# A change to a kernel

A Trainium2 kernel in Tile for eight cores. Each change is traced through the code before it is run; then its result is given, and at the end why.

## The inputs

From the reference program:

~~~python
D_MODEL = 1024
BATCH = 1
SEQ = 2048
DEPTH = 1
N_MIXERS = 4
N_HEADS = 16
HEAD_DIM = D_MODEL // N_HEADS
D_FF = ((8 * D_MODEL // 3 + 127) // 128) * 128
SHORT_CONV_K = 3
CONFORMER_K = 31
FFN_CONV_K = 3
FOX_Q_BLOCK = 128
MOBA_BLOCK = 256
MOBA_TOPK = 3
MOBA_Q_CHUNK = 64
ALIBI_MAX_EXP = 8.0
RMS_EPS = 1e-6
LN_EPS = 1e-5
NEG_INF = -1e30
kernel_name = 'hybrid_interleaved_conv_fox_moba_block'
_drawn_inputs = setup_float32
def setup_float32(seed: int = 0) -> dict:
    key = jax.random.key(0)
    ks = iter(jax.random.split(key, 40))
    f32 = jnp.float32
    D = D_MODEL
    def w(shape, fan_in, mult=1.0):
        return jax.random.normal(next(ks), shape, f32) * (mult * fan_in ** -0.5)
    def gain(shape):
        return 1.0 + 0.02 * jax.random.normal(next(ks), shape, f32)
    def bias(shape):
        return 0.02 * jax.random.normal(next(ks), shape, f32)
    n_a, n_b, n_c, n_d = [len(range(m, DEPTH, N_MIXERS)) for m in range(N_MIXERS)]
    return {
        'x': jax.random.normal(next(ks), (BATCH, SEQ, D), f32),
        'c': jax.random.normal(next(ks), (BATCH, D), f32),
        'ln_mix_g': gain((DEPTH, D)),
        'ln_ffn_g': gain((DEPTH, D)),
        'ada_w': w((DEPTH, D, 6 * D), D, 0.5),
        'ada_b': bias((DEPTH, 6 * D)),
        'ffn_up': w((DEPTH, D, 2 * D_FF), D),
        'ffn_conv': w((DEPTH, FFN_CONV_K, D_FF), FFN_CONV_K),
        'ffn_down': w((DEPTH, D_FF, D), D_FF),
        'sc_in': w((n_a, D, 3 * D), D),
        'sc_conv': w((n_a, SHORT_CONV_K, D), SHORT_CONV_K),
        'sc_out': w((n_a, D, D), D),
        'cf_in': w((n_b, D, 2 * D), D),
        'cf_dw': w((n_b, CONFORMER_K, D), CONFORMER_K),
        'cf_dw_b': bias((n_b, D)),
        'cf_ln_g': gain((n_b, D)),
        'cf_ln_b': bias((n_b, D)),
        'cf_out': w((n_b, D, D), D),
        'fox_in': w((n_c, D, 3 * D + N_HEADS), D),
        'fox_bf': jax.random.uniform(next(ks), (n_c, N_HEADS), f32, 1.0, 4.0),
        'fox_qn': gain((n_c, HEAD_DIM)),
        'fox_kn': gain((n_c, HEAD_DIM)),
        'fox_out': w((n_c, D, D), D),
        'moba_in': w((n_d, D, 3 * D), D),
        'moba_qn': gain((n_d, HEAD_DIM)),
        'moba_kn': gain((n_d, HEAD_DIM)),
        'moba_out': w((n_d, D, D), D),
    }
def setup_float32(seed=0):
    import zlib
    import numpy as np
    out = dict(_drawn_inputs(seed))
    spreads = {}
    factors = {'ln_mix_g': 4.511, 'ln_ffn_g': 39.138}
    for name, (base, spread) in spreads.items():
        noise = np.random.default_rng([zlib.crc32(name.encode()), seed]).standard_normal(out[name].shape)
        drawn = base * np.exp(spread * noise) if base else spread * noise
        out[name] = jnp.asarray(drawn.astype(out[name].dtype))
    for name, factor in factors.items():
        out[name] = (out[name] * factor).astype(out[name].dtype)
    return out
def setup_inputs():
    return {k: jnp.asarray(v).astype(jnp.bfloat16) for k, v in setup_float32(0).items()}
~~~

## The kernel

This version passes the check below.

~~~python
import concourse.bass as bass
import concourse.tile as tile
from concourse import mybir
from concourse.libnrt import PhysicalAddress
from concourse.masks import make_identity
from concourse.replica_groups import get_dma_mask_from_physical, logical_to_physical_core_id
BF = mybir.dt.bfloat16
F32 = mybir.dt.float32
ACT = mybir.ActivationFunctionType
ALU = mybir.AluOpType
D = 1024
DFF = 2816
NJ = DFF // 128
RMS_EPS = 1e-6
GROUPS = [list(range(8))]
PIECES = ((0, 0, 512), (0, 512, 512), (1, 0, 256), (1, 256, 256), (1, 512, 256), (1, 768, 128), (1, 896, 128))
def input_shard_spec():
    return {}
def kernel(tc, ins, outs):
    nc = tc.nc
    x = ins["x"][0]
    out = outs[0][0]
    with (
        tc.sbuf_pool(name="cst", bufs=1) as cst,
        tc.sbuf_pool(name="wk", bufs=1) as wk,
        tc.sbuf_pool(name="tmp", bufs=3) as tmp,
        tc.sbuf_pool(name="wpool", bufs=1) as wp,
        tc.psum_pool(name="psum", bufs=8) as pp,
        tc.manual_schedule(engines={mybir.EngineType.PE, mybir.EngineType.SP}),
    ):
        def psum(dt=F32):
            return pp.tile([128, 512 if dt == F32 else 1024], dt, name="ps", tag="ps")
        def after(load, inst):
            tc.add_manual_dep(
                load.ins, inst.ins.name,
                mybir.DependencyInfo(mybir.DependencyClass.Sync, mybir.DependencyReason.DATA),
                reason="leave the DMA engines to the exchange",
            )
        def to_all(cc, sem, dst, src):
            for arm in tc.SwitchCoreId([mybir.EngineType.Pool], n=128):
                rank = arm.logical % 8
                me = logical_to_physical_core_id(arm.logical)
                peers = [logical_to_physical_core_id(arm.logical - rank + r) for r in range(8)]
                masks = [get_dma_mask_from_physical(me, p) if p != me else 0xFFFF for p in peers]
                free, engines = set(range(16)), {}
                for p, m in sorted(zip(peers, masks), key=lambda pm: bin(pm[1]).count("1")):
                    pick = sorted(e for e in free if m >> e & 1)[:2]
                    free -= set(pick)
                    engines[p] = sum(1 << e for e in pick)
                send = []
                for p in peers:
                    to = PhysicalAddress.from_phys(p)
                    send.append(
                        bass.RemoteDMATransfer(
                            dma_engine_mask=engines[p], src=src,
                            dst=bass.Dst(dst(rank), rid=to.rid, pnc=to.pnc, write_sem=sem.sem),
                        )
                    )
                cc.remote_dma_fused(send)
        c_sb = cst.tile([128, 8], BF, name="c_sb")
        ada1 = cst.tile([128, 8, 256], BF, name="ada1")
        xin = [wk.tile([128, D], BF, name=f"x{t}", tag="e2k", bufs=6) for t in range(2)]
        xh = wk.tile([32, 128], BF, name="xh")
        rows = cst.tile([98, 128], BF, name="rows")
        b1 = cst.tile([2, 128], BF, name="b1")
        b2 = cst.tile([4, 128], BF, name="b2")
        lnm = cst.tile([8, 128], BF, name="lnm")
        ada_w = ins["ada_w"][0].rearrange("(p j) n -> p j n", j=8)
        sc_in = ins["sc_in"][0].rearrange("(k p) n -> p k n", p=128)
        off = {"b": 0, "c": D, "x": 2 * D}
        win = {}
        def load_in(typ, half, q=None, ks=(0, 8)):
            if (typ, half) not in win:
                win[typ, half] = wp.tile([128, 8, 512], BF, name="wbig", tag="wbig", bufs=6)
            o, n = (0, 512) if q is None else (q * 256, 256)
            c0 = off[typ] + half * 512 + o
            k0, k1 = ks
            return nc.sync.dma_start(
                out=win[typ, half][:, k0:k1, o : o + n], in_=sc_in[:, k0:k1, c0 : c0 + n]
            )
        for arm in tc.SwitchCoreId([mybir.EngineType.SP], n=128):
            rank = arm.logical % 8
            r0, c0 = rank * 256, rank * 256
            nc.sync.dma_start(out=ada1[:, 0:6], in_=ada_w[:, 0:6, c0 : c0 + 256])
            nc.sync.dma_start(out=c_sb[:], in_=ins["c"][0].rearrange("(p j) -> p j", j=8))
            nc.sync.dma_start(out=ada1[:, 6:8], in_=ada_w[:, 6:8, c0 : c0 + 256])
            nc.sync.dma_start(out=b1[:], in_=ins["ada_b"][0][c0 : c0 + 256].rearrange("(r c) -> r c", c=128))
            h0 = (r0 + 2044) % 2048
            nc.sync.dma_start(out=xh[:], in_=x[h0 : h0 + 4, :].rearrange("t (k p) -> (t k) p", p=128))
            nc.sync.dma_start(out=xin[1][:], in_=x[r0 + 128 : r0 + 256, :])
            nc.sync.dma_start(out=xin[0][:, 0:576], in_=x[r0 : r0 + 128, 0:576])
            nc.sync.dma_start(out=xin[0][:, 576:1024], in_=x[r0 : r0 + 128, 576:1024])
            nc.sync.dma_start(out=lnm[:], in_=ins["ln_mix_g"][0].rearrange("(k p) -> k p", p=128))
            load_in("c", 0, 0, (0, 6))
        pid = nc.vector.partition_id()
        nc.sync.dma_start(out=rows[0:24], in_=ins["sc_conv"][0].rearrange("t (k p) -> (t k) p", p=128))
        nc.sync.dma_start(out=rows[24:32], in_=ins["ln_ffn_g"][0].rearrange("(k p) -> k p", p=128))
        nc.sync.dma_start(out=rows[32:98], in_=ins["ffn_conv"][0].rearrange("t (k p) -> (t k) p", p=128))
        m1 = cst.tile([16, 128], F32, name="m1")
        m2 = cst.tile([32, 128], BF, name="m2")
        xT = wk.tile([128, 8, 272], BF, name="xT")[:, :, 12:272]
        hT = wk.tile([128, 8, 272], BF, name="hT")[:, :, 12:272]
        with tc.collective(replica_groups=GROUPS, shared_outs=[m1[:], m2[:]], sems=2) as cc:
            with tc.manual_schedule(
                engines={mybir.EngineType.DVE, mybir.EngineType.Activation, mybir.EngineType.Pool}
            ):
                warm = cst.tile([128, 256], BF, name="warm")
                nc.vector.memset(warm[:], 0.0)
                ident = cst.tile([128, 128], BF, name="ident")
                make_identity(nc, ident[:])
                identf = cst.tile([128, 128], F32, name="identf")
                ones = cst.tile([128, 128], BF, name="ones")
                nc.vector.memset(ones[:], 1.0 / D)
                mhalf = cst.tile([128, 4], F32, name="mhalf")
                nc.vector.memset(mhalf[:], -0.5)
                maskt = cst.tile([128, 8], F32, name="maskt")
                nc.vector.memset(maskt[:], 1.0)
                nc.vector.memset(maskt[:, 0:1], 0.0)
                mask = cst.tile([128, 1], F32, name="mask")
                nc.vector.tensor_copy(identf[:], ident[:])
                nc.vector.tensor_copy(mask[:], maskt[:, bass.ds(pid, 1)])
                cs = cst.tile([128, 8], BF, name="cs")
                nc.scalar.activation(cs[:], warm[:, 0:8], ACT.Silu)
                nc.scalar.activation(cs[:], c_sb[:], ACT.Silu)
                ps_w, misc = psum(), psum()
                ps_n = [psum() for _ in range(4)]
                def keep_warm(n, cols=256):
                    for _ in range(n):
                        nc.tensor.matmul(
                            ps_w[:, 0:cols], lhsT=warm[:, 0:128], rhs=warm[:, 0:cols], start=True, stop=True
                        )
                def squares(t, n):
                    junk = tmp.tile([128, 768], BF, name="junk", tag="f4")
                    junk2 = tmp.tile([128, 512], BF, name="junk2", tag="ta")
                    ma = wk.tile([128, 1], F32, name=f"ma{t}")
                    mb = wk.tile([128, 1], F32, name=f"mb{t}")
                    nc.scalar.activation(junk[:, 0:n], xin[t][:, 0:n], ACT.Square, scale=1.0 / 32.0, accum_out=ma[:])
                    nc.vector.scalar_tensor_tensor(
                        junk2[:, 0 : 1024 - n], xin[t][:, n:1024], 1.0 / D, xin[t][:, n:1024], ALU.mult, ALU.mult,
                        accum_out=mb[:],
                    )
                    return ma, mb
                def inv_rms(ma, mb, name):
                    ms = wk.tile([128, 1], F32, name=f"ms_{name}")
                    if name == "1":
                        nc.gpsimd.tensor_scalar(ms[:], ma[:], mb[:], RMS_EPS, ALU.add, ALU.add)
                    else:
                        nc.vector.scalar_tensor_tensor(ms[:], ma[:], RMS_EPS, mb[:], ALU.add, ALU.add)
                    r = wk.tile([128, 1], F32, name=f"r_{name}")
                    nc.gpsimd.tensor_tensor(r[:], ms[:], mhalf[:, 0:1], ALU.pow)
                    return r
                def diag(r):
                    n = r.shape[0]
                    dg = wk.tile([n, n], BF, name=f"dg_{r.name}")
                    nc.vector.tensor_scalar(dg[:], ident[0:n, 0:n], r[:], None, ALU.mult)
                    return dg
                def raw(t, ps):
                    for k in range(8):
                        nc.tensor.transpose(
                            ps[:, k * 128 : k * 128 + 128], xin[t][:, k * 128 : (k + 1) * 128], ident[:]
                        )
                def raw_out(t, ps):
                    nc.scalar.activation(
                        xT[:, :, 4 + t * 128 : 132 + t * 128], ps[:].rearrange("p (k t) -> p k t", k=8), ACT.Copy
                    )
                def normed_at(t, k):
                    at = 256 * (k % 4 // 2) + 128 * t
                    return ps_n[2 * (k // 4) + k % 2][:, at : at + 128]
                def normed(t, dg):
                    for k in (0, 2, 1, 3, 4, 6, 5, 7):
                        nc.tensor.matmul(
                            normed_at(t, k),
                            lhsT=xin[t][:, k * 128 : (k + 1) * 128], rhs=dg[:], start=True, stop=True,
                        )
                def halo(c0, rhs):
                    nc.tensor.matmul(misc[:, c0 : c0 + 32], lhsT=xh[:], rhs=rhs, start=True, stop=True)
                    return misc[:, c0 : c0 + 32].rearrange("p (t k) -> p k t", k=8)
                four = wk.tile([32, 4], F32, name="four")
                nc.vector.tensor_reduce(
                    four[:], identf[0:32, 0:32].rearrange("p (t k) -> p t k", k=8), mybir.AxisListType.X, ALU.add
                )
                same = wk.tile([32, 32], F32, name="same")
                nc.vector.tensor_copy(
                    same[:].rearrange("p (t k) -> p t k", k=8), four[:].unsqueeze(2).to_broadcast([32, 4, 8])
                )
                keep_warm(15)
                ps_x = [psum(BF), psum(BF)]
                for h in range(2):
                    for j in range(8):
                        nc.tensor.matmul(
                            ps_n[3][:, h : h + 1], lhsT=ada1[:, j, h * 128 : h * 128 + 128], rhs=cs[:, j : j + 1],
                            start=j == 0, stop=j == 7,
                        )
                m1c = cst.tile([128, 2], BF, name="m1c")
                sqh = wk.tile([32, 1], F32, name="sqh")
                junkh = wk.tile([32, 128], BF, name="junkh")
                nc.vector.scalar_tensor_tensor(junkh[:], xh[:], 1.0 / D, xh[:], ALU.mult, ALU.mult, accum_out=sqh[:])
                nc.vector.tensor_copy(m1c[:], ps_n[3][:, 0:2])
                keep_warm(2, 128)
                nc.tensor.matmul(ps_n[1][0:32, 0:1], lhsT=same[:], rhs=sqh[:], start=True, stop=True)
                nc.tensor.matmul(ps_n[2][0:2, 0:128], lhsT=m1c[:], rhs=ident[:], start=True, stop=True)
                msh = wk.tile([32, 1], F32, name="msh")
                nc.vector.tensor_scalar(msh[:], ps_n[1][0:32, 0:1], RMS_EPS, None, ALU.add)
                m1s = cst.tile([2, 128], F32, name="m1s")
                m1_ready = nc.vector.tensor_tensor(m1s[:], ps_n[2][0:2, 0:128], b1[:], ALU.add)
                rh = wk.tile([32, 1], F32, name="rh")
                nc.gpsimd.tensor_tensor(rh[:], msh[:], mhalf[0:32, 0:1], ALU.pow)
                to_all(cc, cc.sems[0], lambda r: m1[2 * r : 2 * r + 2, :], m1s[:])
                cc.wait_inc(cc.sems[0], 16, acquire=[m1[:]])
                raw(1, ps_x[1])
                sq1 = squares(1, 704)
                xhT = halo(0, ident[0:32, 0:32])
                r1 = inv_rms(*sq1, "1")
                sq0 = squares(0, 576)
                dgh = diag(rh)
                r0 = inv_rms(*sq0, "0")
                raw(0, ps_x[0])
                nc.tensor.matmul(ps_w[:, 16:24], lhsT=lnm[:], rhs=ident[0:8, 0:8], start=True, stop=True)
                nc.tensor.transpose(ps_w[:, 0:16], m1[:], identf[0:16, 0:16])
                xnhp = halo(32, dgh[:])
                nc.scalar.activation(xT[:, :, 0:4], xhT, ACT.Copy)
                xnh = wk.tile([128, 8, 4], F32, name="xnh")
                nc.scalar.activation(xnh[:], xnhp, ACT.Copy)
                gm = cst.tile([128, 8], F32, name="gm")
                nc.vector.tensor_copy(gm[:], ps_w[:, 16:24])
                dg1 = diag(r1)
                normed(1, dg1)
                gs1 = cst.tile([128, 8], F32, name="gs1")
                sh1 = cst.tile([128, 8], F32, name="sh1")
                nc.vector.scalar_tensor_tensor(gs1[:], ps_w[:, 8:16], 1.0, gm[:], ALU.add, ALU.mult)
                nc.vector.tensor_copy(sh1[:], ps_w[:, 0:8])
                dg0 = diag(r0)
                normed(0, dg0)
                def modulated(k):
                    at = 256 * (k % 4 // 2)
                    src = ps_n[2 * (k // 4) + k % 2][:, at : at + 256]
                    dst = hT[:, k, 4:260]
                    if k % 2 == 0:
                        nc.vector.tensor_scalar(dst, src, gs1[:, k : k + 1], sh1[:, k : k + 1], ALU.mult, ALU.add)
                    else:
                        nc.scalar.activation(
                            dst, src, ACT.Identity, bias=sh1[:, k : k + 1], scale=gs1[:, k : k + 1]
                        )
                hh = wk.tile([128, 8, 4], F32, name="hh")
                nc.vector.scalar_tensor_tensor(
                    hh[:], xnh[:], mask[:], gs1[:].unsqueeze(2).to_broadcast([128, 8, 4]), ALU.mult, ALU.mult
                )
                nc.vector.scalar_tensor_tensor(
                    hT[:, :, 0:4], sh1[:].unsqueeze(2).to_broadcast([128, 8, 4]), mask[:], hh[:], ALU.mult, ALU.add
                )
                for k in range(8):
                    modulated(k)
                for t in range(2):
                    raw_out(t, ps_x[t])
                ones1 = cst.tile([128, 128], F32, name="ones1")
                nc.vector.memset(ones1[:], 1.0)
            after(load_in("c", 0, 0, (6, 8)), m1_ready)
            load_in("x", 0, 0)
            pid_sp = nc.sync.partition_id()
            nc.sync.dma_start(
                out=b2[:],
                in_=ins["ada_b"][0][bass.ds(pid_sp * 512 + 2048, 512)].rearrange("(r c) -> r c", c=128),
            )
            load_in("c", 0, 1)
            load_in("x", 0, 1)
            ada2 = wp.tile([128, 8, 512], BF, name="ada2", tag="L8", bufs=4, padded_shape=[128, 8, 528])
            for q in range(2):
                load_in("c", 1, q)
                load_in("x", 1, q)
            nc.sync.dma_start(
                out=ada2[:],
                in_=ada_w[:, :, bass.ds(pid_sp * 512 + 2048, 512)],
            )
            load_in("b", 0)
            load_in("b", 1)
            up = ins["ffn_up"][0].rearrange("(k p) n -> p k n", p=128)
            down = ins["ffn_down"][0].rearrange("(k p) n -> p k n", p=128)
            wu = {}
            wd = []
            def load_ffn(qs):
                for q in qs:
                    for typ, o in (("u", 0), ("g", DFF)):
                        w = wp.tile([128, 8, 256], BF, name="wup", tag="wup", bufs=11)
                        nc.sync.dma_start(out=w[:], in_=up[:, :, o + q * 256 : o + q * 256 + 256])
                        wu[typ, q] = w
                    for i in {4: (0,), 5: (1,), 6: (2,), 9: (3,), 10: (4, 5)}.get(q, ()):
                        n = min(4, NJ - 4 * i)
                        w = wp.tile([128, 4, D], BF, name="wbig", tag="wbig", bufs=6)
                        nc.sync.dma_start(out=w[:, :n], in_=down[:, 4 * i : 4 * i + n, :])
                        wd.append(w)
            def mm_in(ps, typ, j, k, a=0, b=260):
                nc.tensor.matmul(
                    ps[:, 0 : b - a], lhsT=win[typ, j // 4][:, k, (j % 4) * 128 : (j % 4) * 128 + 128],
                    rhs=hT[:, k, a:b], start=k == 0, stop=k == 7,
                )
            cv = wp.tile([128, 8, 264], F32, name="cv", tag="L8", bufs=4)[:, :, 0:258]
            def conv_mix(j, pc, px):
                cx = tmp.tile([128, 260], BF, name="cx")
                nc.scalar.activation(cx[:], pc[:, 0:260], ACT.Copy)
                p = tmp.tile([128, 260], F32, name="p", tag="ta")
                nc.vector.tensor_tensor(p[:], px[:, 0:260], cx[:], ALU.mult)
                t1 = tmp.tile([128, 258], F32, name="t1", tag="tb")
                nc.scalar.activation(t1[:], p[:, 2:260], ACT.Copy, scale=cols[:, 16 + j : 17 + j])
                t2 = tmp.tile([128, 258], F32, name="t2", tag="tc")
                nc.vector.scalar_tensor_tensor(t2[:], p[:, 1:259], cols[:, 8 + j : 9 + j], t1[:], ALU.mult, ALU.add)
                nc.vector.scalar_tensor_tensor(cv[:, j, :], p[:, 0:258], cols[:, j : j + 1], t2[:], ALU.mult, ALU.add)
            cols = cst.tile([128, 98], F32, name="cols")
            grp = {("c", j): psum() for j in (0, 1)}
            for k in range(8):
                for j in (0, 1):
                    mm_in(grp["c", j], "c", j, k)
            grp.update({("x", j): psum() for j in (0, 1)})
            for k in range(8):
                for j in (0, 1):
                    mm_in(grp["x", j], "x", j, k)
            ps_r = psum()
            nc.tensor.matmul(ps_r[:, 0:98], lhsT=rows[:], rhs=ident[0:98, 0:98], start=True, stop=True)
            nc.vector.tensor_copy(cols[:], ps_r[:, 0:98])
            for j in (0, 1):
                conv_mix(j, grp["c", j], grp["x", j])
            for j in range(2, 8):
                pc, px = psum(), psum()
                for k in range(8):
                    mm_in(pc, "c", j, k)
                if j == 6:
                    ps_m2 = psum()
                    for b in range(4):
                        for i in range(8):
                            nc.tensor.matmul(
                                ps_m2[:, b : b + 1], lhsT=ada2[:, i, b * 128 : b * 128 + 128], rhs=cs[:, i : i + 1],
                                start=i == 0, stop=i == 7,
                            )
                    m2c = cst.tile([128, 4], BF, name="m2c")
                    nc.vector.tensor_copy(m2c[:], ps_m2[:, 0:4])
                for k in range(8):
                    mm_in(px, "x", j, k)
                conv_mix(j, pc, px)
                if j == 7:
                    ps_t2 = psum(BF)
                    nc.tensor.transpose(ps_t2[0:4, 0:128], m2c[:], ident[:])
                    m2s = cst.tile([4, 128], BF, name="m2s")
                    m2_ready = nc.vector.tensor_tensor(m2s[:], ps_t2[0:4, 0:128], b2[:], ALU.add)
                    to_all(cc, cc.sems[1], lambda r: m2[4 * r : 4 * r + 4, :], m2s[:])
                    cc.wait_inc(cc.sems[1], 16, acquire=[m2[:]])
                    wout = []
                    sc_out = ins["sc_out"][0].rearrange("(k p) n -> p k n", p=128)
                    for half in range(2):
                        w = wp.tile([128, 8, 512], BF, name=f"wout{half}", tag="L8", bufs=4)
                        for o in (0, 256):
                            c0 = half * 512 + o
                            ld = nc.sync.dma_start(out=w[:, :, o : o + 256], in_=sc_out[:, :, c0 : c0 + 256])
                            if c0 == 0:
                                after(ld, m2_ready)
                        wout.append(w)
                    load_ffn(range(8))
        gat = wk.tile([128, 8, 272], BF, name="gat")[:, :, 14:272]
        spans = ((0, 130), (130, 258))
        def b_block(h, j):
            a, b = spans[h]
            pb = psum()
            for k in range(8):
                mm_in(pb, "b", j, k, a + 2, b + 2)
            nc.vector.tensor_tensor(gat[:, j, a:b], pb[:, 0 : b - a], cv[:, j, a:b], ALU.mult)
        for j in range(8):
            b_block(0, j)
        for j in range(2):
            b_block(1, j)
        ps_c2 = psum(BF)
        nc.tensor.transpose(ps_c2[:, 0:32], m2[:], ident[0:32, 0:32])
        mod2 = cst.tile([128, 32], F32, name="mod2")
        nc.vector.tensor_copy(mod2[:], ps_c2[:, 0:32])
        gs2 = cst.tile([128, 8], F32, name="gs2")
        nc.vector.scalar_tensor_tensor(gs2[:], mod2[:, 16:24], 1.0, cols[:, 24:32], ALU.add, ALU.mult)
        sh2 = mod2[:, 8:16]
        row2 = nc.dram_tensor("row2", [8, 128], BF)
        nc.gpsimd.dma_start(out=row2[:], in_=m2[24:32, :])
        gt2 = wk.tile([128, D], BF, name="gt2", tag="e2k", bufs=6)
        nc.gpsimd.dma_start(out=gt2[:], in_=row2[:].rearrange("r c -> (r c)").unsqueeze(0).to_broadcast([128, D]))
        gt1 = mod2[:, 0:8]
        x1T = wk.tile([128, 8, 272], BF, name="x1T")[:, :, 14:272]
        h2T = wk.tile([128, 8, 272], BF, name="h2T")[:, :, 14:272]
        def out_proj(h, j):
            a, b = spans[h]
            py = psum()
            for k in range(8):
                nc.tensor.matmul(
                    py[:, 0 : b - a], lhsT=wout[j // 4][:, k, (j % 4) * 128 : (j % 4) * 128 + 128],
                    rhs=gat[:, k, a:b], start=k == 0, stop=k == 7,
                )
            nc.vector.scalar_tensor_tensor(
                x1T[:, j, a:b], py[:, 0 : b - a], gt1[:, j : j + 1], xT[:, j, 2 + a : 2 + b], ALU.mult, ALU.add
            )
            sq = tmp.tile([128, 130], BF, name="sq", bufs=10)
            nc.scalar.activation(sq[:, 0 : b - a], x1T[:, j, a:b], ACT.Square)
            return sq
        sh2m = cst.tile([128, 8], F32, name="sh2m")
        nc.vector.tensor_scalar(sh2m[:], sh2, mask[:], None, ALU.mult)
        def ssq(h, sqs):
            s0 = 2 if h == 0 else 0
            ps = psum()
            for j in range(8):
                nc.tensor.matmul(ps[:, 0:1], lhsT=sqs[j][:, s0 : s0 + 128], rhs=ones[:, 0:1], start=j == 0, stop=j == 7)
            for j in range(8 if h == 0 else 0):
                nc.tensor.matmul(ps[:, 1:3], lhsT=ones[:], rhs=sqs[j][:, 0:2], start=j == 0, stop=j == 7)
            n = 3 if h == 0 else 1
            ms = wk.tile([128, 4], F32, name=f"n_ms{h}")
            r = wk.tile([128, 4], F32, name=f"n_r{h}")
            nc.vector.tensor_scalar(ms[:, :n], ps[:, :n], RMS_EPS, None, ALU.add)
            nc.gpsimd.tensor_tensor(r[:, 0:1], ms[:, 0:1], mhalf[:, 0:1], ALU.pow)
            diag = wk.tile([128, 128], F32, name=f"diag{h}")
            nc.vector.tensor_scalar(diag[:], identf[:], r[:, 0:1], None, ALU.mult)
            if h == 0:
                rb = wk.tile([128, 2], F32, name="rb")
                nc.gpsimd.tensor_tensor(rb[:], ms[:, 1:3], mhalf[:, 0:2], ALU.pow)
                return diag, rb
            return diag
        def spread(diag, h):
            ps = psum()
            nc.tensor.matmul(ps[:, 0:128], lhsT=ones1[:], rhs=diag[:], start=True, stop=True)
            bs = wk.tile([128, 128], F32, name=f"bs{h}")
            nc.scalar.activation(bs[:], ps[:, 0:128], ACT.Copy)
            return ps, bs
        def before(r):
            u = wk.tile([128, 8, 2], F32, name="u")
            nc.vector.tensor_tensor(
                u[:], x1T[:, :, 0:2], r[:].unsqueeze(1).to_broadcast([128, 8, 2]), ALU.mult
            )
            v = wk.tile([128, 8, 2], F32, name="v")
            nc.vector.scalar_tensor_tensor(
                v[:], u[:], mask[:], gs2[:].unsqueeze(2).to_broadcast([128, 8, 2]), ALU.mult, ALU.mult
            )
            nc.vector.tensor_tensor(
                h2T[:, :, 0:2], v[:], sh2m[:].unsqueeze(2).to_broadcast([128, 8, 2]), ALU.add
            )
        def modulate(h, k, bc):
            a, b = (2, 130) if h == 0 else spans[1]
            t = tmp.tile([128, 128], F32, name="hn", bufs=4)
            if k in ((5, 7) if h == 0 else (1, 3, 5, 7)):
                nc.gpsimd.tensor_tensor(t[:], x1T[:, k, a:b], bc[1][:], ALU.mult)
                if h == 0:
                    nc.scalar.activation(
                        h2T[:, k, a:b], t[:], ACT.Identity, bias=sh2[:, k : k + 1], scale=gs2[:, k : k + 1]
                    )
                else:
                    nc.gpsimd.tensor_scalar(
                        h2T[:, k, a:b], t[:], gs2[:, k : k + 1], sh2[:, k : k + 1], ALU.mult, ALU.add
                    )
            else:
                nc.vector.scalar_tensor_tensor(
                    t[:], x1T[:, k, a:b], gs2[:, k : k + 1], bc[0][:, 0:128], ALU.mult, ALU.mult
                )
                nc.scalar.activation(h2T[:, k, a:b], t[:], ACT.Identity, bias=sh2[:, k : k + 1])
        res = wk.tile([128, 2, D], BF, name="res")
        def x1_nat(k):
            nc.sync.dma_start_transpose(out=res[:, :, k * 128 : k * 128 + 128], in_=x1T[:, k, 2:258])
        act = [wk.tile([128, 256], BF, name=f"act{j}") for j in range(NJ)]
        def mm_u(pu, j, k, a, n):
            q, o = j // 2, (j % 2) * 128
            nc.tensor.matmul(
                pu[:, 0 : n + 2], lhsT=wu["u", q][:, k, o : o + 128], rhs=h2T[:, k, a : a + n + 2],
                start=k == 0, stop=k == 7,
            )
        def mm_g(pg, j, k, a, n):
            q, o = j // 2, (j % 2) * 128
            nc.tensor.matmul(
                pg[:, 0:n], lhsT=wu["g", q][:, k, o : o + 128], rhs=h2T[:, k, a + 2 : a + n + 2],
                start=k == 0, stop=k == 7,
            )
        def glu(j, a, n, pu, pg):
            w = [cols[:, 32 + 22 * i + j : 33 + 22 * i + j] for i in range(3)]
            t1 = tmp.tile([128, 256], F32, name="f1", tag="ta")
            nc.scalar.activation(t1[:, :n], pu[:, 2 : n + 2], ACT.Copy, scale=w[2])
            t2 = tmp.tile([128, 256], F32, name="f2", tag="tb")
            nc.vector.scalar_tensor_tensor(t2[:, :n], pu[:, 1 : n + 1], w[1], t1[:, :n], ALU.mult, ALU.add)
            t3 = tmp.tile([128, 256], F32, name="f3", tag="tc")
            nc.vector.scalar_tensor_tensor(t3[:, :n], pu[:, 0:n], w[0], t2[:, :n], ALU.mult, ALU.add)
            s = tmp.tile([128, 256], F32, name="f4", tag="f4")
            nc.scalar.activation(s[:, :n], t3[:, :n], ACT.Silu)
            nc.vector.tensor_tensor(act[j][:, a : a + n], pg[:, 0:n], s[:, :n], ALU.mult)
        def ffn(j, a, n):
            pu, pg = psum(), psum()
            for k in range(8):
                mm_u(pu, j, k, a, n)
            for k in range(8):
                mm_g(pg, j, k, a, n)
            glu(j, a, n, pu, pg)
        def ffn_pair(j0, a, n, aside=None):
            ps = [(psum(), psum()) for _ in range(2)]
            for k in range(8):
                if aside and k == 6:
                    aside()
                for i in range(2):
                    mm_u(ps[i][0], j0 + i, k, a, n)
                    mm_g(ps[i][1], j0 + i, k, a, n)
            for i in range(2):
                glu(j0 + i, a, n, *ps[i])
        SPLIT = 8
        sqa = [out_proj(0, j) for j in range(8)]
        for j in range(2, 4):
            b_block(1, j)
        diag_a, rb = ssq(0, sqa)
        for j in range(4, 8):
            b_block(1, j)
        bc_a = spread(diag_a, 0)
        before(rb)
        sqb = []
        for j in range(8):
            sqb.append(out_proj(1, j))
            modulate(0, j, bc_a)
        half_b = []
        def ssq_b():
            with tc.high_priority():
                half_b.append(ssq(1, sqb))
        for k in range(8):
            x1_nat(k)
        load_ffn(range(8, NJ // 2))
        ffn_pair(0, 0, 128, ssq_b)
        ffn(2, 0, 128)
        with tc.high_priority():
            bc_b = spread(half_b[0], 1)
        for j in range(3, SPLIT):
            ffn(j, 0, 128)
            for k in {3: (1, 3, 5, 7, 0, 2), 4: (4, 6)}.get(j, ()):
                modulate(1, k, bc_b)
        for j in range(2):
            ffn(j, 128, 128)
        for j in range(2, SPLIT):
            ffn(j, 128, 128)
        for j in range(SPLIT, NJ):
            ffn(j, 0, 256)
        land = [wp.tile([128, 7 * 512], BF, name=f"land{b}", tag="L8", bufs=4) for b in range(4)]
        nc.vector.tensor_copy(land[0][:, 0:1], act[18][:, 255:256])
        with tc.collective(replica_groups=GROUPS, shared_outs=[b[:] for b in land], sems=len(PIECES)) as cc:
            last = PIECES[-1]
            tail = [wp.tile([128, 16, 128], BF, name="wup", tag="wup", bufs=11) for _ in range(2)]
            for i, w in enumerate(wd):
                n = min(4, NJ - 4 * i)
                nc.gpsimd.tensor_tensor(
                    tail[i // 4][:, (i % 4) * 4 : (i % 4) * 4 + n, :], w[:, 0:n, 896:1024],
                    gt2[:, 896:1024].unsqueeze(1).to_broadcast([128, n, 128]), ALU.mult,
                )
            for t, c0, n in PIECES:
                ps = psum()
                if (t, c0, n) == last:
                    nc.tensor.matmul(ps[:, :n], lhsT=x1T[:, 7, 130:258], rhs=ident[:], start=True, stop=False)
                    for j in range(NJ):
                        nc.tensor.matmul(
                            ps[:, :n], lhsT=act[j][:, 128:256], rhs=tail[j // 16][:, j % 16, :],
                            start=False, stop=j == NJ - 1,
                        )
                    nc.vector.tensor_copy(res[:, t, c0 : c0 + n], ps[:, :n])
                    continue
                for j in range(NJ):
                    nc.tensor.matmul(
                        ps[:, :n], lhsT=act[j][:, t * 128 : t * 128 + 128],
                        rhs=wd[j // 4][:, j % 4, c0 : c0 + n], start=j == 0, stop=j == NJ - 1,
                    )
                for i in range(0, n, 256):
                    m, c = min(n, 256), c0 + i
                    o = tmp.tile([128, 256], F32, name="o", tag="ta")
                    nc.vector.tensor_tensor(
                        o[:, :m], ps[:, i : i + m], gt2[:, c : c + m], ALU.mult
                    )
                    nc.vector.tensor_tensor(res[:, t, c : c + m], o[:, :m], res[:, t, c : c + m], ALU.add)
            def landing(i):
                t, c0, n = PIECES[i]
                if n == 128:
                    return whole(t, 768, 256)[:, :, c0 - 768 : c0 - 640]
                return whole(t, c0, n)
            def whole(t, c0, n):
                at = 7 * (c0 % 512)
                return land[2 * t + c0 // 512][:, at : at + 7 * n].rearrange("p (r n) -> p r n", r=7)
            out_r = out.rearrange("(r t p) f -> t p r f", t=2, p=128)
            for arm in tc.SwitchCoreId([mybir.EngineType.Pool, mybir.EngineType.SP, mybir.EngineType.Activation], n=128):
                rank = arm.logical % 8
                root = logical_to_physical_core_id(arm.logical - rank)
                if rank == 0:
                    cc.wait_entry_barrier(synchronizes=[b[:] for b in land])
                    total = sum(
                        bin(get_dma_mask_from_physical(logical_to_physical_core_id(arm.logical + r), root)).count("1")
                        for r in range(1, 8)
                    )
                    for i in range(len(PIECES)):
                        cc.wait_inc(cc.sems[i], total, acquire=[landing(i)])
                    for t, c0, n in PIECES[:-2] + ((1, 768, 256),):
                        nc.scalar.dma_start(out=out_r[t][:, 0, c0 : c0 + n], in_=res[:, t, c0 : c0 + n])
                        nc.sync.dma_start(out=out_r[t][:, 1:8, c0 : c0 + n], in_=whole(t, c0, n))
                else:
                    me = logical_to_physical_core_id(arm.logical)
                    to = PhysicalAddress.from_phys(root)
                    for i, (t, c0, n) in enumerate(PIECES):
                        cc.remote_dma(
                            landing(i)[:, rank - 1, :], res[:, t, c0 : c0 + n], remote_sem=cc.sems[i],
                            pid=to.pnc, routing_id=to.rid, dma_engine_mask=get_dma_mask_from_physical(me, root),
                        )
~~~

## The check

Each version is built for the chip and then run in the instruction-level simulator with its race detector on. The run must end, and the outputs must be finite and agree with the reference within bounds. A version can fail by a data race, a semaphore race, a deadlock, NaN or inf, wrong values, a read of memory that it has not written, or a refusal by the build. The simulator fills memory that was never written with NaN and refuses most reads of bytes that still belong to an earlier tile. Tile gives a tile its slot at its first write; tiles of one tag take their slots in the order in which the code first writes them, while other ready work may be reordered; a deadlock over slots is found when the kernel is built.

## Change 1, to the kernel above

~~~diff
--- before.py
+++ after.py
@@ -59,7 +59,7 @@
                 cc.remote_dma_fused(send)
         c_sb = cst.tile([128, 8], BF, name="c_sb")
         ada1 = cst.tile([128, 8, 256], BF, name="ada1")
-        xin = [wk.tile([128, D], BF, name=f"x{t}", tag="e2k", bufs=6) for t in range(2)]
+        xin = [wk.tile([128, D], BF, name=f"x{t}", tag="e2k", bufs=3) for t in range(2)]
         xh = wk.tile([32, 128], BF, name="xh")
         rows = cst.tile([98, 128], BF, name="rows")
         b1 = cst.tile([2, 128], BF, name="b1")
@@ -221,9 +221,9 @@
                 nc.scalar.activation(xT[:, :, 0:4], xhT, ACT.Copy)
                 xnh = wk.tile([128, 8, 4], F32, name="xnh")
                 nc.scalar.activation(xnh[:], xnhp, ACT.Copy)
+                dg1 = diag(r1)
                 gm = cst.tile([128, 8], F32, name="gm")
                 nc.vector.tensor_copy(gm[:], ps_w[:, 16:24])
-                dg1 = diag(r1)
                 normed(1, dg1)
                 gs1 = cst.tile([128, 8], F32, name="gs1")
                 sh1 = cst.tile([128, 8], F32, name="sh1")
@@ -252,8 +252,10 @@
                     modulated(k)
                 for t in range(2):
                     raw_out(t, ps_x[t])
-                ones1 = cst.tile([128, 128], F32, name="ones1")
-                nc.vector.memset(ones1[:], 1.0)
+                one = cst.tile([128, 1], BF, name="one")
+                nc.vector.memset(one[:], 1.0)
+                ident_d = cst.tile([128, 128], BF, name="ident_d")
+                nc.vector.tensor_scalar(ident_d[:], ident[:], float(D), None, ALU.mult)
             after(load_in("c", 0, 0, (6, 8)), m1_ready)
             load_in("x", 0, 0)
             pid_sp = nc.sync.partition_id()
@@ -318,51 +320,79 @@
             nc.vector.tensor_copy(cols[:], ps_r[:, 0:98])
             for j in (0, 1):
                 conv_mix(j, grp["c", j], grp["x", j])
+            csf = cst.tile([128, 8], F32, name="csf")
+            nc.vector.tensor_copy(csf[:], cs[:])
+            fold_v = tmp.tile([128, 512], F32, name="fold_v", bufs=2)
+            folded = [cst.tile([128, 512], BF, name=f"folded{i}") for i in range(2)]
+            part = tmp.tile([128, 512], F32, name="fold_p", bufs=2)
+            folds = [0]
+            def fold(n):
+                nonlocal fold_v
+                for _ in range(n):
+                    i = folds[0]
+                    folds[0] += 1
+                    if i == 0:
+                        nc.vector.tensor_scalar(fold_v[:], ada2[:, 0], csf[:, 0:1], None, ALU.mult)
+                        nc.gpsimd.tensor_scalar(part[:], ada2[:, 4], csf[:, 4:5], None, ALU.mult)
+                        p2 = tmp.tile([128, 512], F32, name="fold_p", bufs=2)
+                        nc.gpsimd.tensor_scalar(p2[:], ada2[:, 5], csf[:, 5:6], None, ALU.mult)
+                        nc.gpsimd.tensor_tensor(folded[1][:], part[:], p2[:], ALU.add)
+                        continue
+                    o = tmp.tile([128, 512], F32, name="fold_v", bufs=2) if i < 3 else folded[0]
+                    nc.vector.scalar_tensor_tensor(o[:], ada2[:, i], csf[:, i : i + 1], fold_v[:], ALU.mult, ALU.add)
+                    fold_v = o
             for j in range(2, 8):
                 pc, px = psum(), psum()
                 for k in range(8):
                     mm_in(pc, "c", j, k)
-                if j == 6:
+                for k in range(8):
+                    mm_in(px, "x", j, k)
+                conv_mix(j, pc, px)
+                if j >= 6:
+                    fold(2)
+            wout = [wp.tile([128, 8, 512], BF, name=f"wout{half}", tag="L8", bufs=4) for half in range(2)]
+            sc_out = ins["sc_out"][0].rearrange("(k p) n -> p k n", p=128)
+            def load_out(i):
+                c0 = i * 256
+                return nc.sync.dma_start(
+                    out=wout[i // 2][:, :, c0 % 512 : c0 % 512 + 256], in_=sc_out[:, :, c0 : c0 + 256]
+                )
+            load_out(0)
+            gat = wk.tile([128, 8, 272], BF, name="gat")[:, :, 14:272]
+            spans = ((0, 130), (130, 258))
+            def b_block(h, j):
+                a, b = spans[h]
+                pb = psum()
+                for k in range(8):
+                    mm_in(pb, "b", j, k, a + 2, b + 2)
+                nc.vector.tensor_tensor(gat[:, j, a:b], pb[:, 0 : b - a], cv[:, j, a:b], ALU.mult)
+            for j in range(8):
+                b_block(0, j)
+                if j == 3:
                     ps_m2 = psum()
                     for b in range(4):
-                        for i in range(8):
+                        cols_b = slice(b * 128, b * 128 + 128)
+                        for i in (6, 7):
                             nc.tensor.matmul(
-                                ps_m2[:, b : b + 1], lhsT=ada2[:, i, b * 128 : b * 128 + 128], rhs=cs[:, i : i + 1],
-                                start=i == 0, stop=i == 7,
+                                ps_m2[:, b : b + 1], lhsT=ada2[:, i, cols_b], rhs=cs[:, i : i + 1], start=i == 6, stop=False
+                            )
+                        for i in (1, 0):
+                            nc.tensor.matmul(
+                                ps_m2[:, b : b + 1], lhsT=folded[i][:, cols_b], rhs=one[:], start=False, stop=i == 0
                             )
                     m2c = cst.tile([128, 4], BF, name="m2c")
                     nc.vector.tensor_copy(m2c[:], ps_m2[:, 0:4])
-                for k in range(8):
-                    mm_in(px, "x", j, k)
-                conv_mix(j, pc, px)
-                if j == 7:
+                if j == 4:
                     ps_t2 = psum(BF)
                     nc.tensor.transpose(ps_t2[0:4, 0:128], m2c[:], ident[:])
                     m2s = cst.tile([4, 128], BF, name="m2s")
                     m2_ready = nc.vector.tensor_tensor(m2s[:], ps_t2[0:4, 0:128], b2[:], ALU.add)
                     to_all(cc, cc.sems[1], lambda r: m2[4 * r : 4 * r + 4, :], m2s[:])
                     cc.wait_inc(cc.sems[1], 16, acquire=[m2[:]])
-                    wout = []
-                    sc_out = ins["sc_out"][0].rearrange("(k p) n -> p k n", p=128)
-                    for half in range(2):
-                        w = wp.tile([128, 8, 512], BF, name=f"wout{half}", tag="L8", bufs=4)
-                        for o in (0, 256):
-                            c0 = half * 512 + o
-                            ld = nc.sync.dma_start(out=w[:, :, o : o + 256], in_=sc_out[:, :, c0 : c0 + 256])
-                            if c0 == 0:
-                                after(ld, m2_ready)
-                        wout.append(w)
+                    after(load_out(1), m2_ready)
+                    load_out(2)
+                    load_out(3)
                     load_ffn(range(8))
-        gat = wk.tile([128, 8, 272], BF, name="gat")[:, :, 14:272]
-        spans = ((0, 130), (130, 258))
-        def b_block(h, j):
-            a, b = spans[h]
-            pb = psum()
-            for k in range(8):
-                mm_in(pb, "b", j, k, a + 2, b + 2)
-            nc.vector.tensor_tensor(gat[:, j, a:b], pb[:, 0 : b - a], cv[:, j, a:b], ALU.mult)
-        for j in range(8):
-            b_block(0, j)
         for j in range(2):
             b_block(1, j)
         ps_c2 = psum(BF)
@@ -374,11 +404,12 @@
         sh2 = mod2[:, 8:16]
         row2 = nc.dram_tensor("row2", [8, 128], BF)
         nc.gpsimd.dma_start(out=row2[:], in_=m2[24:32, :])
-        gt2 = wk.tile([128, D], BF, name="gt2", tag="e2k", bufs=6)
+        gt2 = wk.tile([128, D], BF, name="gt2", tag="e2k", bufs=3)
         nc.gpsimd.dma_start(out=gt2[:], in_=row2[:].rearrange("r c -> (r c)").unsqueeze(0).to_broadcast([128, D]))
         gt1 = mod2[:, 0:8]
         x1T = wk.tile([128, 8, 272], BF, name="x1T")[:, :, 14:272]
         h2T = wk.tile([128, 8, 272], BF, name="h2T")[:, :, 14:272]
+        sqs = [wk.tile([128, 8, 130], BF, name=f"sq{h}") for h in range(2)]
         def out_proj(h, j):
             a, b = spans[h]
             py = psum()
@@ -390,33 +421,37 @@
             nc.vector.scalar_tensor_tensor(
                 x1T[:, j, a:b], py[:, 0 : b - a], gt1[:, j : j + 1], xT[:, j, 2 + a : 2 + b], ALU.mult, ALU.add
             )
-            sq = tmp.tile([128, 130], BF, name="sq", bufs=10)
-            nc.scalar.activation(sq[:, 0 : b - a], x1T[:, j, a:b], ACT.Square)
-            return sq
+            nc.scalar.activation(sqs[h][:, j, 0 : b - a], x1T[:, j, a:b], ACT.Square)
         sh2m = cst.tile([128, 8], F32, name="sh2m")
         nc.vector.tensor_scalar(sh2m[:], sh2, mask[:], None, ALU.mult)
-        def ssq(h, sqs):
+        def ssq(h):
             s0 = 2 if h == 0 else 0
             ps = psum()
             for j in range(8):
-                nc.tensor.matmul(ps[:, 0:1], lhsT=sqs[j][:, s0 : s0 + 128], rhs=ones[:, 0:1], start=j == 0, stop=j == 7)
-            for j in range(8 if h == 0 else 0):
-                nc.tensor.matmul(ps[:, 1:3], lhsT=ones[:], rhs=sqs[j][:, 0:2], start=j == 0, stop=j == 7)
-            n = 3 if h == 0 else 1
-            ms = wk.tile([128, 4], F32, name=f"n_ms{h}")
-            r = wk.tile([128, 4], F32, name=f"n_r{h}")
-            nc.vector.tensor_scalar(ms[:, :n], ps[:, :n], RMS_EPS, None, ALU.add)
-            nc.gpsimd.tensor_tensor(r[:, 0:1], ms[:, 0:1], mhalf[:, 0:1], ALU.pow)
-            diag = wk.tile([128, 128], F32, name=f"diag{h}")
-            nc.vector.tensor_scalar(diag[:], identf[:], r[:, 0:1], None, ALU.mult)
+                nc.tensor.matmul(ps[:, 0:1], lhsT=sqs[h][:, j, s0 : s0 + 128], rhs=ones[:, 0:1], start=j == 0, stop=j == 7)
             if h == 0:
+                nc.tensor.matmul(ps[:, 8:24], lhsT=ones[:], rhs=sqs[0][:, :, 0:2], start=True, stop=True)
+            ms = wk.tile([128, 1], F32, name=f"n_ms{h}")
+            r = wk.tile([128, 1], F32, name=f"n_r{h}")
+            nc.vector.tensor_scalar(ms[:], ps[:, 0:1], RMS_EPS, None, ALU.add)
+            nc.gpsimd.tensor_tensor(r[:], ms[:], mhalf[:, 0:1], ALU.pow)
+            if h == 0:
+                mb = wk.tile([128, 2], F32, name="n_mb")
+                nc.vector.tensor_reduce(
+                    mb[:], ps[:, 8:24].rearrange("p (k t) -> p t k", k=8), mybir.AxisListType.X, ALU.add
+                )
+                mbe = wk.tile([128, 2], F32, name="n_mbe")
+                nc.vector.tensor_scalar(mbe[:], mb[:], RMS_EPS, None, ALU.add)
                 rb = wk.tile([128, 2], F32, name="rb")
-                nc.gpsimd.tensor_tensor(rb[:], ms[:, 1:3], mhalf[:, 0:2], ALU.pow)
-                return diag, rb
-            return diag
+                nc.gpsimd.tensor_tensor(rb[:], mbe[:], mhalf[:, 0:2], ALU.pow)
+            diag = [wk.tile([128, 128], BF, name=f"diag{h}{i}") for i in range(2)]
+            nc.vector.tensor_scalar(diag[0][:], ident_d[:], r[:], None, ALU.mult)
+            nc.vector.scalar_tensor_tensor(diag[1][:], ident_d[:], r[:], diag[0][:], ALU.mult, ALU.subtract)
+            return (diag, rb) if h == 0 else diag
         def spread(diag, h):
             ps = psum()
-            nc.tensor.matmul(ps[:, 0:128], lhsT=ones1[:], rhs=diag[:], start=True, stop=True)
+            for i in range(2):
+                nc.tensor.matmul(ps[:, 0:128], lhsT=ones[:], rhs=diag[i][:], start=i == 0, stop=i == 1)
             bs = wk.tile([128, 128], F32, name=f"bs{h}")
             nc.scalar.activation(bs[:], ps[:, 0:128], ACT.Copy)
             return ps, bs
@@ -495,22 +530,22 @@
             for i in range(2):
                 glu(j0 + i, a, n, *ps[i])
         SPLIT = 8
-        sqa = [out_proj(0, j) for j in range(8)]
+        for j in range(8):
+            out_proj(0, j)
         for j in range(2, 4):
             b_block(1, j)
-        diag_a, rb = ssq(0, sqa)
+        diag_a, rb = ssq(0)
         for j in range(4, 8):
             b_block(1, j)
         bc_a = spread(diag_a, 0)
         before(rb)
-        sqb = []
         for j in range(8):
-            sqb.append(out_proj(1, j))
+            out_proj(1, j)
             modulate(0, j, bc_a)
         half_b = []
         def ssq_b():
             with tc.high_priority():
-                half_b.append(ssq(1, sqb))
+                half_b.append(ssq(1))
         for k in range(8):
             x1_nat(k)
         load_ffn(range(8, NJ // 2))
~~~

### Trace

1. Hunks in order.
 - `xin`: tag `e2k` goes from `bufs=6` to `bufs=3`.
 - `dg1 = diag(r1)` moves ahead of `gm`.
 - `ones1` goes; `one` [128,1] BF and `ident_d` [128,128] BF arrive in `cst`.
 - `csf`, `folded0/1` (`cst`), `fold_v`, `fold_p` (`tmp`, two slots each) and `fold()` are new.
 - The `ps_m2` product moves from `conv_mix` j=6 to `b_block(0, 3)`; transpose, `to_all` and `sems[1]` wait move to `b_block(0, 4)`.
 - `wout` loads become `load_out(0..3)`; the first loses its `after`.
 - `gt2` takes `bufs=3`.
 - `sqs` (two [128,8,130] BF in `wk`) replaces tag `sq` with 10 slots in `tmp`.
 - `ssq`, `spread`: one N=16 matmul for the two edge columns, and a two-term BF `diag`.

2. Does `e2k` with three slots run short? Its tiles are `x0`, `x1` and `gt2`: three first writes, three slots. No rotation takes place.

3. Does moving `dg1` wait for something later? It reads `r1` from Pool, whose inputs come from `squares(1, 704)`, and `ident`. None depends on `gm`, so the DVE order has no cycle.

4. Are the fold sums complete? At j=6 `fold(2)` runs i=0 and 1: i=0 writes `fold_v` from `ada2[:, 0]`, and Pool writes `folded[1]` from slices 4 and 5; i=1 writes a second `fold_v`. At j=7, i=2 takes a third `fold_v`, which reuses the first slot after i=1 has read it, and i=3 writes `folded[0]`. So `folded[0]` covers 0 to 3, `folded[1]` covers 4 and 5, and PE covers 6 and 7 directly: eight slices, each once. `part` and `p2` use the two `fold_p` slots. `csf` is copied from `cs` after the second Silu. Pool reads only SBUF here.

5. Is `ps_m2` accumulated properly? For b=0 the matmuls are i=6 (start), i=7, `folded[1]`, `folded[0]` (stop). The b=1 start clears the written bits of the bank, but the Trainium skill's PSUM page says that bits are cleared and not data, so finished column 0 survives. `one` is 1.0 and BF like `folded`. The extra rounding of two BF partial sums is small.

6. Does the moved exchange hang? PE runs `b_block(0,0..3)`, then `ps_m2`, `b_block(0,4)`, then the transpose of `m2c`. `m2c` needs only `ps_m2`. The "b" weights are issued on SP before `load_out(0)`. `after(load_out(1), m2_ready)` blocks SP until DVE writes `m2s`, which needs nothing from a later SP load. `load_ffn(range(8))` follows as before. `m2` is first read in `ps_c2`, after `wait_inc(..., acquire=[m2[:]])`. No cycle appears.

7. Are `wout` and tag `L8` still ordered? First writes are `ada2`, `cv`, `wout0` (`load_out(0)`), `wout1` (`load_out(2)`): four slots. The `land` tiles then reuse them after their readers. The four loads cover columns 0–255, 256–511 of each tile before `out_proj` reads them. The early load may share DMA engines with the exchange, which costs time only.

8. `ssq`: column 0 finishes before the start matmul on columns 8–23. The rhs `sqs[0][:, :, 0:2]` gives 16 columns ordered (k, t), and the reduction view `p t k` sums over k into F32. `ident_d` holds 1024 and `ones` 1/1024, both exact in BF. `diag[1]` carries the rounding residue of `diag[0]`, so `spread` recovers r to about 16 bits. `ones1` has no remaining reader.

9. Is there space? Growth: `fold_v` 4096, `fold_p` 4096, `folded` 2048, `sqs` 4160. Savings: 6144 from `e2k`, 2880 from `sq`, 512 from `ones1`. Net is about 5 KiB, so a byte sum per partition is due, with padding to 32 bytes.
 - `wp`: `wbig` 6×8192=49152; `L8` 4×8448=33792; `wup` 11×4096=45056. Sum 128000.
 - `tmp`: `f4` 3×1536=4608; `ta`, `tb`, `tc` 3×1056 each=9504; `cx` 1632; `hn` 2048; the folds 8192. Sum 25984.
 - `wk`: `e2k` 6144; `xT`, `hT`, `gat`, `x1T`, `h2T` 5×4352=21760; `sqs` 4160; `res` 4096; `act` 22×512=11264; four `diag` 1024; `bs` 1024; `xh` 256; `dg_` tiles 576; `four` to `rh` 512; `xnh`, `hh` 256; `u`, `v` 128; small statistics 480. Sum 51680.
 - `cst`: `ada1` 4096; `folded` 2048; `rows`, `b1`, `b2`, `lnm`, `m2`, `ident`, `ones`, `ident_d`, `m2s` 9×256=2304; `m1`, `warm`, `identf`, `m1s` 2048; `cols` 416; `mod2` 128; fourteen small ones 448. Sum 11488.
 Total 217152 bytes.

10. What is the limit? The Trainium skill's SBUF page gives 224 KiB active and about 208 KiB usable after the 16 KiB descriptor scratch: 212992 bytes. The new total is 4160 over. Cross-check with the old code: `cst` 9632, `wk` 53600, `tmp` 20672, `wp` 128000, total 211904, which fits with 1088 to spare. The constants agree with a kernel tuned to that limit. Dropping all 32-byte padding recovers well under 2 KiB, so padding does not close the gap. The pools are opened together in one `with`, so none lends its bytes to another.

11. Weighing: data flow, accumulation, exchange order and slot rotation all close. The remaining fault is space, about 4 KiB beyond the usable partition, and it would be met at build before any run. The residual doubt is the exact size of the reserve. The forecast is a refusal by the build for lack of SBUF.

Verdict before the run: the build refuses it (chance of passing: 35 in 100).

### Result

The version was refused by the build.

~~~text
ValueError: Not enough space for pool "wpool" with 125 kb per partition, max_allocated=0 in MemoryType.SB. There was 120.78125 kb per partition left
Pool allocated at kernel.py:35
~~~

## Trying a fix

Steps 9 and 10 found this fault. The message puts `wpool` at 125 kb (the 128000 bytes of step 9) against 120.78125 kb left, so 4320 bytes are missing, near the 4160 forecast. The folds' 8192 bytes in `tmp` can share `e2k`, whose `xin` tiles are dead by then.

~~~diff
--- before.py
+++ after.py
@@ -60,5 +60,5 @@
         c_sb = cst.tile([128, 8], BF, name="c_sb")
         ada1 = cst.tile([128, 8, 256], BF, name="ada1")
-        xin = [wk.tile([128, D], BF, name=f"x{t}", tag="e2k", bufs=3) for t in range(2)]
+        xin = [wk.tile([128, D], BF, name=f"x{t}", tag="e2k", bufs=4) for t in range(2)]
         xh = wk.tile([32, 128], BF, name="xh")
         rows = cst.tile([98, 128], BF, name="rows")
@@ -323,7 +323,7 @@
             csf = cst.tile([128, 8], F32, name="csf")
             nc.vector.tensor_copy(csf[:], cs[:])
-            fold_v = tmp.tile([128, 512], F32, name="fold_v", bufs=2)
+            fold_v = wk.tile([128, 512], F32, name="fold_v", tag="e2k", bufs=4)
             folded = [cst.tile([128, 512], BF, name=f"folded{i}") for i in range(2)]
-            part = tmp.tile([128, 512], F32, name="fold_p", bufs=2)
+            part = wk.tile([128, 512], F32, name="fold_p", tag="e2k", bufs=4)
             folds = [0]
             def fold(n):
@@ -335,9 +335,9 @@
                         nc.vector.tensor_scalar(fold_v[:], ada2[:, 0], csf[:, 0:1], None, ALU.mult)
                         nc.gpsimd.tensor_scalar(part[:], ada2[:, 4], csf[:, 4:5], None, ALU.mult)
-                        p2 = tmp.tile([128, 512], F32, name="fold_p", bufs=2)
+                        p2 = wk.tile([128, 512], F32, name="fold_p", tag="e2k", bufs=4)
                         nc.gpsimd.tensor_scalar(p2[:], ada2[:, 5], csf[:, 5:6], None, ALU.mult)
                         nc.gpsimd.tensor_tensor(folded[1][:], part[:], p2[:], ALU.add)
                         continue
-                    o = tmp.tile([128, 512], F32, name="fold_v", bufs=2) if i < 3 else folded[0]
+                    o = wk.tile([128, 512], F32, name="fold_v", tag="e2k", bufs=4) if i < 3 else folded[0]
                     nc.vector.scalar_tensor_tensor(o[:], ada2[:, i], csf[:, i : i + 1], fold_v[:], ALU.mult, ALU.add)
                     fold_v = o
@@ -405,5 +405,5 @@
         row2 = nc.dram_tensor("row2", [8, 128], BF)
         nc.gpsimd.dma_start(out=row2[:], in_=m2[24:32, :])
-        gt2 = wk.tile([128, D], BF, name="gt2", tag="e2k", bufs=3)
+        gt2 = wk.tile([128, D], BF, name="gt2", tag="e2k", bufs=4)
         nc.gpsimd.dma_start(out=gt2[:], in_=row2[:].rearrange("r c -> (r c)").unsqueeze(0).to_broadcast([128, D]))
         gt1 = mod2[:, 0:8]
~~~

`tmp` loses 8192 bytes and `e2k` gains one 2048-byte slot, so 6144 come back against 4320 missing and 1824 stay free. The new risk is rotation: `x1`, `x0`, the first `fold_v`, `part`, `p2`, two more `fold_v` and `gt2` share four slots. Each reuse waits only for readers earlier in the code, so no cycle arises. A second fault behind the refusal, such as the three-dimensional `rhs` in `ssq`, is the larger doubt. Chance of passing: 79 in 100.

The patched version passed the check.

The pass confirms that the pools now fit and that the `e2k` rotation builds and runs; the three-dimensional `rhs` in `ssq`, doubted in the forecast, also passed. The patched version was not run on a chip. The patch cures the shortage and keeps every part of the change, giving up the separate `tmp` slots for the folds and one of the three slots that the change had cut from `e2k`. The 1824 spare bytes are arithmetic that the pass does not measure.

## Why change 1 failed

The rule is the budget of step 10: all SBUF pools share one partition, and the pool opened last must fit in what the earlier ones leave.

`wpool` itself did not grow. The three pools before it grew by 5248 bytes net: `tmp` by 5312 and `cst` by 1856, while `wk` shrank by 1920. The passing kernel was protected by its spare room, 5248 - 4320 = 928 bytes.

On a chip. The build refuses this version, so no program exists and nothing reaches a chip.

The trace in hindsight. The forecast was right. Steps 9 and 10 decided it by adding the pools in bytes. The sums of 128000, 25984, 51680 and 11488 recount correctly, as does the old total of 211904.

Step 10 is false in "The new total is 4160 over": the shortage was 4320. With the first three pools at 89152, the budget was 212832 rather than 212992; the printed code does not explain the 160 bytes. In the same step "1088 to spare" becomes 928.

The doubt in step 11 about the exact limit is settled to that extent. The findings of steps 2 to 8 on order and values could not be run in the refused version. The patched version passed with those lines kept, except that `e2k` now has four slots and does rotate, so step 2 and the slots of step 4 no longer describe it.

To carry over. When a change adds wide scratch tiles to a kernel that nearly fills SBUF, add every pool in bytes per partition, slots times widest tile per tag, and check the last pool against what the earlier ones leave. Cuts elsewhere need not pay for the new tiles: here 9536 bytes saved in `e2k`, `sq` and `ones1` met 14784 added.
